# A change to a kernel

A Trainium2 kernel in Tile. Each change is traced through the code before it is run; then its result is given, and at the end why.

## The inputs

From the reference program:

~~~python
D_MODEL = 1024
BATCH = 1
SEQ = 1024
DEPTH = 1
MEM_LEN = 256
EPS = 1e-6
LRU_WIDTH = 512
LRU_BLOCKS = 8
LRU_BLOCK = LRU_WIDTH // LRU_BLOCKS
CONV_WIDTH = 4
LRU_C = 8.0
MLA_HEADS = 8
QK_NOPE = 64
QK_ROPE = 32
QK_HEAD = QK_NOPE + QK_ROPE
V_DIM = 64
Q_LORA = 256
KV_LORA = 128
MLA_WIDTH = MLA_HEADS * V_DIM
ROPE_THETA = 10000.0
Q_BLOCK = 128
MIX_WIDTH = LRU_WIDTH + MLA_WIDTH
OFF_Y = LRU_WIDTH
OFF_CQ = 2 * LRU_WIDTH
OFF_CKV = OFF_CQ + Q_LORA
OFF_KR = OFF_CKV + KV_LORA
IN_COLS = OFF_KR + QK_ROPE
MEM_HEADS = 4
MEM_HEAD_DIM = 128
MEM_WIDTH = MEM_HEADS * MEM_HEAD_DIM
D_FF = 2816
FFN_CONV = 3
kernel_name = "hybrid_rglru_mla_memxattn_convffn_encoder"
~~~

The reference program's inputs, by name, type and shape:

~~~text
x: float32 [1, 1024, 1024]
mem: float32 [1, 256, 1024]
positions: int32 [1, 1024]
attn_norm: float32 [1, 1024]
w_in: float32 [1, 1024, 1440]
lru_conv_w: float32 [1, 2, 4, 512]
lru_conv_b: float32 [1, 2, 512]
lru_w_a: float32 [1, 2, 8, 64, 64]
lru_b_a: float32 [1, 2, 512]
lru_w_i: float32 [1, 2, 8, 64, 64]
lru_b_i: float32 [1, 2, 512]
lru_lambda: float32 [1, 2, 512]
q_a_norm: float32 [1, 256]
w_uq: float32 [1, 256, 768]
kv_a_norm: float32 [1, 128]
w_ukv: float32 [1, 128, 1024]
mla_q_norm: float32 [1, 96]
mla_k_norm: float32 [1, 96]
lru_out_norm: float32 [1, 512]
mla_out_norm: float32 [1, 512]
w_out: float32 [1, 1024, 1024]
mem_attn_norm: float32 [1, 1024]
mem_norm: float32 [1, 1024]
w_mem_q: float32 [1, 1024, 512]
w_mem_kv: float32 [1, 1024, 1024]
mem_q_norm: float32 [1, 128]
mem_k_norm: float32 [1, 128]
w_mem_o: float32 [1, 512, 1024]
ffn_norm: float32 [1, 1024]
w_up: float32 [1, 1024, 5632]
ffn_conv_w: float32 [1, 3, 5632]
ffn_conv_b: float32 [1, 5632]
w_down: float32 [1, 2816, 1024]
~~~

## The kernel

This version passes the check below. Parts that the changes do not touch are left out, as marked.

~~~python
import math
from contextlib import ExitStack
import numpy as np
import concourse.bass as bass
import concourse.tile as tile
from concourse import mybir
from concourse.masks import make_identity
from concourse._compat import with_exitstack
F32 = mybir.dt.float32
F32R = mybir.dt.float32r
I32 = mybir.dt.int32
AF = mybir.ActivationFunctionType
ALU = mybir.AluOpType
AX = mybir.AxisListType
PSUM = bass.MemoryType.PSUM
S = 1024
D = 1024
P = 128
NT = S // P
KD = D // P
LRU = 512
NJ = LRU // P
HEADS = 8
NOPE = 64
ROPE = 32
HALF = ROPE // 2
QKH = NOPE + ROPE
VD = 64
QL = 256
KVL = 128
OFF_CQ = 2 * LRU
LAT = QL + KVL + ROPE
MEM = 256
MH = 4
MHD = 128
MW = MH * MHD
DFF = 2816
NF = DFF // P
EPS = 1e-6
INV_FREQ = [float.fromhex(v) for v in (
# ... lines 41 to 44 left out
def parts(c, bits, n):
    out = []
    for _ in range(n - 1):
        if c == 0.0:
            out.append(0.0)
            continue
        m, e = math.frexp(c)
        h = math.ldexp(round(math.ldexp(m, bits)), e - bits)
        out.append(h)
        c -= h
    out.append(float(np.float32(c)))
    return out
TWO_PI = 2.0 * math.pi
PI_HI = 6.28318530717958647692
TP = parts(PI_HI, 12, 3)
def wrapped(v):
    from decimal import Decimal, getcontext
    getcontext().prec = 60
    tp = Decimal("6.28318530717958647692528676655900576839433879875021164194989")
    r = Decimal(v) % tp
    return float(r - tp if r > tp / 2 else r)
C0 = parts(wrapped(4096), 12, 2)
C1 = parts(wrapped(4096 * 1024), 12, 2)
MAGIC = 12582912.0
@with_exitstack
def trunk_layer(ctx: ExitStack, tc: tile.TileContext, a: dict, out: bass.AP):
    nc = tc.nc
    act, dve, pool, pe = nc.scalar, nc.vector, nc.gpsimd, nc.tensor
    const = ctx.enter_context(tc.tile_pool(name="const", bufs=1))
    big = ctx.enter_context(tc.tile_pool(name="big", bufs=4, side="right", reuse_waits="tile"))
    psA = ExitStack()
    pb2 = psA.enter_context(tc.tile_pool(name="pb2", bufs=2, space=PSUM, reuse_waits="tile"))
    pb1 = psA.enter_context(tc.tile_pool(name="pb1", bufs=4, space=PSUM, reuse_waits="tile"))
    abcd = ExitStack()
    wp = abcd.enter_context(tc.tile_pool(name="wp", bufs=12, reuse_waits="tile"))
    lrs = ExitStack()
    lrup = lrs.enter_context(tc.tile_pool(name="lrup", bufs=1, reuse_waits="tile"))
    ident = const.tile([P, P], F32, name="ident")
    make_identity(nc, ident)
    ones = const.tile([P, 2], F32, name="ones")
    pool.memset(ones, 1.0)
    nhalf = const.tile([P, 16], F32, name="nhalf")
    pool.memset(nhalf, -0.5)
    def f(t):
        return t.bitcast(F32)
    def mm(ps, l, r, start, stop):
        return pe.matmul(ps, lhsT=l, rhs=r, start=start, stop=stop)
    def mm3(ps, lh, ll, rh, rl, start, stop):
        mm(ps, lh, rh, start, False)
        mm(ps, lh, rl, False, False)
        return mm(ps, ll, rh, False, stop)
    def wload(load):
        raw = wp.tile([P, 1024], F32, tag="raw", bufs=2, name="raw")
        load(raw)
        return raw
    def wunit(load, n=1024, gains=None, eng="pool"):
        raw = wload(load)
        return wsplit(raw, n, gains, eng)
    def wsplit(raw, n=1024, gains=None, eng="pool"):
        hi = wp.tile([P, 1024], F32R, tag="w", name="whi")
        lo = wp.tile([P, 1024], F32R, tag="w", name="wlo")
        w = n // len(gains) if gains else n
        for i in range(n // w):
            sl = slice(i * w, (i + 1) * w)
            if eng == "pool":
                if gains:
                    pool.tensor_scalar(raw[:, sl], raw[:, sl], gains[i], 0.0, ALU.mult, ALU.add)
                pool.tensor_scalar(hi[:, sl], raw[:, sl], 1.0, 0.0, ALU.mult, ALU.add)
                pool.tensor_sub(lo[:, sl], raw[:, sl], f(hi)[:, sl])
            elif gains:
                act.activation(hi[:, sl], raw[:, sl], AF.Copy, scale=gains[i])
                dve.scalar_tensor_tensor(lo[:, sl], raw[:, sl], gains[i], f(hi)[:, sl], ALU.mult, ALU.subtract)
            else:
                act.activation(hi[:, sl], raw[:, sl], AF.Copy)
                dve.tensor_sub(lo[:, sl], raw[:, sl], f(hi)[:, sl])
        return hi, lo
    def rsqrt(dst, ss, n):
        pool.tensor_scalar(dst, ss, 1.0 / n, EPS, ALU.mult, ALU.add)
        return pool.tensor_tensor(dst, dst, nhalf[:, :dst.shape[-1]], ALU.pow)
    def pairs(raw, src):
        nc.sync.dma_start(raw.rearrange("p (k c) -> p k c", k=2), src.rearrange("(k p) c -> p k c", p=P))
    w_in = a["w_in"][0]
    def w_in_load(c0):
        def load(raw):
            nc.sync.dma_start(raw.rearrange("p (k c) -> p k c", k=KD),
                              w_in[:, c0:c0 + P].rearrange("(k p) c -> p k c", p=P))
        return wload(load)
    bcs = ExitStack()
    bc = bcs.enter_context(tc.tile_pool(name="bc", bufs=1, reuse_waits="tile"))
    ab = ExitStack()
    tp = ab.enter_context(tc.tile_pool(name="tp", bufs=2, reuse_waits="tile"))
    sm = ab.enter_context(tc.tile_pool(name="sm", bufs=2, reuse_waits="tile"))
    gba = tp.tile([P, D], F32, tag="xr", bufs=2, name="gba")
    xts = []
    for t in range(NT):
        xt = tp.tile([P, D], F32, tag=("xf", "xf", "th0", "th0", "th1", "th1", "th1", "a")[t],
# ... lines 141 to 148 left out
    hT = [[big.tile([P, KD, 512], F32R, tag="big", name=f"hT{h}{s}") for s in range(2)] for h in range(2)]
    scr = lrup.tile([P, NJ, S], F32, tag="lru", name="scr")
    for t in range(NT):
        xt = xts[t]
        ss = sm.tile([P, 1], F32, tag="ss", bufs=4, name="ss")
        act.activation(scr[:, t % 4, :], xt, AF.Square, accum_out=ss)
        rs = sm.tile([P, 1], F32, tag="rs", bufs=4, name="rs")
# ... lines 156 to 162 left out
        for q in range(2):
            ps = pb1.tile([P, 512], F32, tag="b1", name="psx")
# ... lines 165 to 170 left out
    RR = tp.tile([P, 6, P], F32, tag="xr", bufs=2, name="RR")
# ... lines 172 to 175 left out
    def addrows(name, ap, n, w=P):
        r = pos[0]
        rows[name] = r
        pos[0] += n
        nc.sync.dma_start(R1[r:r + n, :w], ap)
# ... lines 181 to 195 left out
    pcols = const.tile([P, P], F32, name="pcols")
    pt = pb1.tile([P, 512], F32, tag="b1", name="ptp")
    pe.transpose(pt[:, :P], R1, ident)
    dve.tensor_copy(pcols, pt[:, :P])
    def col(name, i=0):
        r = rows[name] + i
        return pcols[:, r:r + 1]
    def cols(name, n):
        r = rows[name]
        return pcols[:, r:r + n]
    pool.memset(pcols[NOPE:QKH, rows["q_g"]:rows["q_g"] + 2], 1.0)
    kgs = const.tile([P, 1], F32, name="kgs")
    pool.tensor_scalar(kgs, pcols[:, rows["k_g"]:rows["k_g"] + 1], QKH ** -0.5, 0.0, ALU.mult, ALU.add)
    fcw = const.tile([P, 4 * 44], F32, name="fcw")
# ... lines 210 to 213 left out
    pt = pb1.tile([P, 512], F32, tag="b1", name="ptp2")
# ... lines 215 to 223 left out
    pt = pb1.tile([P, 512], F32, tag="b1", name="ptpos")
    pe.transpose(pt[:, :NT], posf, ident[:NT, :NT])
    posc = const.tile([P, NT], F32, name="posc")
    dve.tensor_copy(posc, pt[:, :NT])
    hb = const.tile([P, 16], F32, name="hb")
    pool.tensor_scalar(hb, cols("b_a", 16), 0.5, 0.0, ALU.mult, ALU.add)
    sp4 = const.tile([P, 16], F32, name="sp4")
# ... lines 231 to 253 left out
    sp2 = const.tile([P, 8], F32, name="sp2")
    pool.tensor_scalar(sp2, sp4[:, :8], 0.5, 0.0, ALU.mult, ALU.add)
    def in_proj(c0):
# ... lines 257 to 260 left out
        ps = pb2.tile([P, S], F32, tag="b2", name="psin")
# ... lines 262 to 268 left out
    lru = lrup.tile([P, NJ, S], F32, tag="lru", name="lru")
    wg = {}
    def gate_unit(jj):
        def load(raw):
            pool.memset(raw, 0.0)
            rv = raw.rearrange("p (j d g c) -> p j d g c", j=2, d=2, g=2)
            for b in range(2):
                for gi, nm in enumerate(("lru_w_a", "lru_w_i")):
                    for d in range(2):
                        nc.sync.dma_start(
                            rv[64 * b:64 * b + 64, :, d, gi, 64 * b:64 * b + 64],
                            a[nm][0, d].rearrange("(j b) p c -> b p j c", b=2)[b][:, 2 * jj:2 * jj + 2, :])
        wg[jj] = wunit(load)
    ssl = const.tile([P, NT], F32, name="ssl")
    ssm = const.tile([P, NT], F32, name="ssm")
    krss = bc.tile([P, NT], F32, name="krss")
    rqC = bc.tile([P, NT, ROPE], F32, name="rqC")
    rqS = bc.tile([P, NT, ROPE], F32, name="rqS")
    krs = bc.tile([P, NT, ROPE], F32, name="krs")
    def group_rs(dst, sq):
        ps = pb1.tile([P, 512], F32, tag="b1", name="pss")
        for t in range(NT):
            pe.matmul(ps[:, 2 * t:2 * t + 2], lhsT=sq[:, t * P:(t + 1) * P], rhs=ones, start=True, stop=True)
        dve.tensor_copy(dst, ps[:, :2 * NT].rearrange("p (t two) -> p t two", two=2)[:, :, 0])
        rsqrt(dst, dst, LRU)
    def xr_stage(j):
        ps = in_proj(j * P)
        xr = tp.tile([P, S + 6], F32, tag="xr", bufs=2, name="xr")
        pool.memset(xr[:, 0:3], 0.0)
        pool.memset(xr[:, S + 3:S + 6], 0.0)
        act.activation(xr[:, 3:S + 3], ps, AF.Copy)
        return xr
    def y_stage(j):
        ps = in_proj(LRU + j * P)
        y = lru[:, j, :]
        act.activation(y, ps, AF.Copy)
        t = tp.tile([P, S], F32, tag="yt", bufs=1, name="yt")
        dve.scalar_tensor_tensor(t, y, 0.044715, y, ALU.mult, ALU.mult)
        dve.scalar_tensor_tensor(t, t, 1.0, y, ALU.add, ALU.mult)
        act.activation(t, t, AF.Tanh, scale=math.sqrt(2.0 / math.pi))
        dve.scalar_tensor_tensor(y, t, 1.0, y, ALU.add, ALU.mult)
    def lru_stage(j, xr):
        hs = []
        for d in range(2):
            i = d * 4 + j
            xf = tp.tile([P, S], F32, tag="xf", name="xf")
# ... lines 315 to 319 left out
            xh = tp.tile([P, S], F32R, tag="th0", name="xh")
            xl = tp.tile([P, S], F32R, tag="th1", bufs=4, name="xl")
# ... lines 322 to 325 left out
            for h in range(2):
                for g in range(2):
                    ps = pb1.tile([P, 512], F32, tag="b1", name="psg")
# ... lines 329 to 332 left out
            thr = tp.tile([P, S], F32, tag="th0", name="thr")
            thi = tp.tile([P, S], F32, tag="th1", bufs=4, name="thi")
# ... lines 335 to 338 left out
            av = tp.tile([P, S], F32, tag="a", name="av")
# ... lines 340 to 349 left out
            else:
                dve.tensor_tensor_scan(h[:, ::-1], av[:, ::-1], thi[:, ::-1], 0.0, ALU.mult, ALU.add)
            hs.append(h)
        pool.tensor_add(hs[0], hs[0], hs[1])
        y = lru[:, j, :]
        dve.scalar_tensor_tensor(y, hs[0], 0.5, y, ALU.mult, ALU.mult)
    wl_ = []
    def lat_units():
        for kk in range(4):
            def load(raw, kk=kk):
                nc.sync.dma_start(raw[:, :2 * LAT].rearrange("p (k c) -> p k c", k=2),
                                  w_in[kk * 2 * P:(kk + 1) * 2 * P, OFF_CQ:OFF_CQ + LAT].rearrange("(k p) c -> p k c", p=P))
            wl_.append(wunit(load, 2 * LAT))
    cns = sm.tile([P, NT, LAT], F32, tag="cns", bufs=1, name="cns")
    def latents(t):
        h, o = t // 4, (t % 4) * P
        ps = pb2.tile([P, S], F32, tag="b2", name="pslat")
        for k in range(KD):
            wh, wl = wl_[k // 2]
            c = (k % 2) * LAT
            mm3(ps[:, :LAT], hT[h][0][:, k, o:o + P], hT[h][1][:, k, o:o + P],
                wh[:, c:c + LAT], wl[:, c:c + LAT], k == 0, k == KD - 1)
        cn = cns[:, t]
        act.activation(cn, ps[:, :LAT], AF.Copy)
        s2 = sm.tile([P, 2], F32, tag="s2", name="s2")
# ... lines 375 to 378 left out
        pool.tensor_tensor(s2, s2, nhalf[:, :2], ALU.pow)
        dve.tensor_scalar(cn[:, :QL], cn[:, :QL], s2[:, 0:1], None, ALU.mult)
        dve.tensor_scalar(cn[:, QL:QL + KVL], cn[:, QL:QL + KVL], s2[:, 1:2], None, ALU.mult)
    def rotated(dst, src, tmp, i, t0, n, nh):
        C = rC[i][:, t0:t0 + n, :].unsqueeze(2).to_broadcast([P, n, nh, ROPE])
        for a_, b_ in ((0, HALF), (HALF, 0)):
            Sb = rS[i][:, t0:t0 + n, a_:a_ + HALF].unsqueeze(2).to_broadcast([P, n, nh, HALF])
            pool.tensor_tensor(tmp[:, :, :, a_:a_ + HALF], src[:, :, :, b_:b_ + HALF], Sb, ALU.mult)
        pool.tensor_tensor(dst, src, C, ALU.mult)
        pool.tensor_add(dst, dst, tmp)
    def rope_tables():
        rtt = tp.tile([P, 8, NT * HALF], F32, tag="yt", bufs=1, name="rtt")
        invf = rtt[:, 7, 64:64 + HALF]
        for i, v in enumerate(INV_FREQ):
            pool.memset(invf[:, i:i + 1], v)
        ang = rtt[:, 6]
# ... lines 395 to 398 left out
        def rint(dst, src, scale):
            dve.tensor_scalar(dst, src, scale, MAGIC, ALU.mult, ALU.add)
            dve.tensor_scalar(dst, dst, -MAGIC, None, ALU.add)
        def reduce2pi(v, tmp):
            rint(tmp, v, 1.0 / TWO_PI)
            for c in TP:
                dve.scalar_tensor_tensor(v, tmp, -c, v, ALU.mult, ALU.add)
# ... lines 406 to 409 left out
        dve.scalar_tensor_tensor(n0, n1, -1024.0, n, ALU.mult, ALU.add)
        dve.tensor_scalar(v1, n1, C1[0], None, ALU.mult)
        dve.tensor_scalar(v0, n0, C0[0], None, ALU.mult)
        for v in (ang, v1, v0):
            reduce2pi(v, tmp)
# ... lines 415 to 420 left out
        dve.tensor_scalar(ang, ang, PI32, -PI32, ALU.min, ALU.max)
        dve.tensor_scalar(v0, ang, -1.0, None, ALU.mult)
        dve.tensor_tensor(v0, v0, ang, ALU.min)
        dve.tensor_scalar(v0, v0, float(np.float32(math.pi / 2)), None, ALU.add)
        act.activation(v1, ang, AF.Sin)
        act.activation(v0, v0, AF.Sin)
        grow = rtt[:, 7, :64].rearrange("p (a b) -> p a b", a=2)
        nc.sync.dma_start(grow[:, 0, :], a["mla_q_norm"][0, NOPE:QKH].partition_broadcast(P))
        nc.sync.dma_start(grow[:, 1, :], a["mla_k_norm"][0, NOPE:QKH].partition_broadcast(P))
        rC, rS = [], []
        for i in range(2):
            if i == 0:
                C, T = rqC, rqS
            else:
                C = krs
                T = sm.tile([P, NT, ROPE], F32, tag="rS", bufs=1, name="rS")
# ... lines 437 to 443 left out
            dve.tensor_mul(T[:, :, HALF:], s3, g1)
            rC.append(C)
            rS.append(T)
        return rC, rS
    xrs = {0: xr_stage(0)}
# ... lines 449 to 466 left out
    for kk in range(2):
        def load(raw, kk=kk):
            nc.sync.dma_start(raw[:, :768], a["w_uq"][0, kk * P:(kk + 1) * P, :])
        wuq.append(wunit(load, 768, [col("qa_g", kk)]))
    wukv = wunit(lambda raw: nc.sync.dma_start(raw, a["w_ukv"][0]), 1024, [col("kva_g")])
    hp = [big.tile([P, 4096], F32, tag="big", name=f"hp{p}") for p in range(4)]
    hq = [t[:, :1536].rearrange("p (t h c) -> p t h c", t=NT, h=2) for t in hp]
    hkv = [t[:, 1536:3584].rearrange("p (t h c) -> p t h c", t=NT, h=2) for t in hp]
    rq, rk, rqk = {}, {}, {}
    half = NT // 2
    def inv_root(r, tmp):
        y, b = tmp
        dve.tensor_scalar(y.bitcast(I32), r.bitcast(I32), 1, None, ALU.logical_shift_right)
        dve.tensor_scalar(y.bitcast(I32), y.bitcast(I32), -1, 0x5f3759df, ALU.mult, ALU.add)
        for k in range(3):
            dve.tensor_tensor(b, r, y, ALU.mult)
            dve.scalar_tensor_tensor(b, b, -0.5, y, ALU.mult, ALU.mult)
            dve.scalar_tensor_tensor(y if k < 2 else r, b, 1.5, y, ALU.add, ALU.mult)
    def head_stats(p, th, tmp):
        if th == 0:
            rqk[p] = bc.tile([P, 2, NT, 2], F32, tag="rqk", bufs=2, name="rqk")
            rq[p], rk[p] = rqk[p][:, 0], rqk[p][:, 1]
        sl = slice(th * half, (th + 1) * half)
        q, kv = hq[p][:, sl], hkv[p][:, sl]
        sk = tmp([P, half, 2, QKH], "sqk")
        act.activation(sk[:, :, :, :NOPE], kv[:, :, :, :NOPE], AF.Square, scale=QKH ** -0.5)
        dve.reduce_sum(rk[p][:, sl], sk[:, :, :, :NOPE], axis=AX.X)
        dve.tensor_tensor(rk[p][:, sl], rk[p][:, sl], krss[:, sl].unsqueeze(2).to_broadcast([P, half, 2]), ALU.add)
        sq = tmp([P, half, 2, QKH], "sqk")
        act.activation(sq, q, AF.Square, scale=QKH ** -0.5)
        dve.reduce_sum(rq[p][:, sl], sq, axis=AX.X)
        dve.tensor_scalar(rq[p][:, sl], rq[p][:, sl], EPS, None, ALU.add)
        qrot = q[:, :, :, NOPE:]
        rotated(qrot, qrot, sq[:, :, :, :ROPE], 0, th * half, half, 2)
    def head_roots(p, th, tmp):
        t32 = tmp([P, 2, 2, half, 2], "t32")
        inv_root(rqk[p][:, :, th * half:(th + 1) * half, :], (t32[:, 0], t32[:, 1]))
    sacc = {}
    def chunks(n=4):
        return [slice(i * S // n, (i + 1) * S // n) for i in range(n)]
    def squares(key, src, first, acc, tmp, last=False):
        if first:
            sacc[key] = acc([P, S], "acc")
            act.activation(sacc[key], src, AF.Square)
        else:
            t = tmp([P, S], "acct")
            act.activation(t, src, AF.Square)
            if last:
                dve.tensor_add(sacc[key], sacc[key], t)
                return
            for c in chunks():
                pool.tensor_add(sacc[key][:, c], sacc[key][:, c], t[:, c])
    def tp_tile(tag, bufs):
        return lambda shape, name: tp.tile(shape, F32, tag=tag, bufs=bufs, name=name)
    mT = [[wp.tile([P, 4, MEM], F32R, tag="w", name="mT") for _ in range(2)]
          for q in range(2)]
    def mem_rows(m):
        mr = tp.tile([P, D], F32, tag="xf", name="mr")
        nc.sync.dma_start(mr, a["mem"][0, m * P:(m + 1) * P, :])
        ss = sm.tile([P, 1], F32, tag="ss", bufs=4, name="ss")
        rs = sm.tile([P, 1], F32, tag="rs", bufs=4, name="rs")
        act.activation(tp.tile([P, D], F32, tag="th1", bufs=4, name="msq"), mr, AF.Square, accum_out=ss)
        rsqrt(rs, ss, D)
        dve.tensor_scalar(mr, mr, rs, None, ALU.mult)
        for q in range(2):
            ps = pb1.tile([P, 512], F32, tag="b1", name="psm")
# ... lines 533 to 539 left out
    for t in range(NT):
        cn = cns[:, t]
        pc = pb1.tile([P, 512], F32, tag="b1", name="psc")
        for i in range(3):
            pe.transpose(pc[:, i * P:(i + 1) * P], cn[:, i * P:(i + 1) * P], ident)
        chl = tp.tile([P, 2, 384], F32R, tag="xr", name="chl")
# ... lines 546 to 548 left out
        pk = pb2.tile([P, 2, 512], F32, tag="b2", name="pk")
# ... lines 550 to 554 left out
        pq = pb2.tile([P, 2, 512], F32, tag="b2", name="pq")
# ... lines 556 to 562 left out
        if t == 0:
            kraw = cns[:, :, QL + KVL:].unsqueeze(2)
            ktmp = tp.tile([P, NT, ROPE], F32, tag="yt", bufs=1, name="ktmp")
# ... lines 566 to 579 left out
    def mem_kv_half(n):
        pkv = [pb1.tile([P, 512], F32, tag="b1", name="pkv") for _ in range(2)]
        for kk in range(4):
            wh, wl = wunit(lambda raw: pairs(raw, a["w_mem_kv"][0, kk * 2 * P:(kk + 1) * 2 * P, n * 512:(n + 1) * 512]),
                           1024, [col("mem_n", 2 * kk), col("mem_n", 2 * kk + 1)], "ad")
            for k2 in range(2):
                k = kk * 2 + k2
                th, tl = mT[k // 4]
                c = k2 * 512
                for m in range(2):
                    with tc.issue_after(last_q.ins):
                        mm3(pkv[m], th[:, k % 4, m * P:(m + 1) * P], tl[:, k % 4, m * P:(m + 1) * P],
                            wh[:, c:c + 512], wl[:, c:c + 512], k == 0, k == KD - 1)
        for m in range(2):
            if n == 0:
                kvr.append(wp.tile([P, 1024], F32, tag="w", name="kvr"))
            act.activation(kvr[m][:, n * 512:(n + 1) * 512], pkv[m], AF.Copy)
    mem_kv_half(0)
    ab.close()
    cs = ExitStack()
    cp = cs.enter_context(tc.tile_pool(name="cp", bufs=2, reuse_waits="tile"))
    mix = {}
    mla_f = {}
    for tag, bufs, n in (("acc", 1, S), ("acct", 1, S), ("mo", 2, S), ("ot", 1, 4 * P), ("vt", 2, S)):
        cp.tile([P, n], F32, tag=tag, bufs=bufs, name=tag)
    def cp_tile(tag):
        return lambda shape, name: cp.tile(shape, F32, tag=tag, bufs=1, name=name)
    later = []
    def to_mix(name, srcs, fast=False):
        m = big.tile([P, 2, 2, S], F32R, tag="big", name=name)
        for i, s in enumerate(srcs):
            if fast:
                act.activation(m[:, 0, i, :], s, AF.Copy)
                dve.tensor_sub(m[:, 1, i, :], s, f(m)[:, 0, i, :])
            else:
                for c in chunks():
                    hi, lo = m[:, 0, i, c], m[:, 1, i, c]
                    later.append(lambda hi=hi, v=s[:, c]: pool.tensor_scalar(hi, v, 1.0, 0.0, ALU.mult, ALU.add))
                    later.append(lambda hi=hi, lo=lo, v=s[:, c]: pool.tensor_sub(lo, v, f(hi)))
        return m
    NQ = HEADS * NT
    vts, kTs, qTs, prs, pTs, pos_ = {}, {}, {}, {}, {}, {}
    def tr96(src, gcol, dst):
        ps = pb1.tile([P, 512], F32, tag="b1", name="ps96")
        for i in range(4):
            pe.transpose(ps[:QKH, i * P:(i + 1) * P], src[:, i, :], ident)
        act.activation(dst[:, 0, :], ps[:QKH, :], AF.Copy, scale=gcol)
        dve.scalar_tensor_tensor(dst[:, 1, :], ps[:QKH, :], gcol, f(dst)[:, 0, :], ALU.mult, ALU.subtract)
    def prep_v(H):
        vt = cp.tile([P, NT, 2, VD], F32R, tag="vt", name="vt")
        v = hkv[H // 2][:, :, H % 2, NOPE:]
        pool.tensor_scalar(vt[:, :, 0, :], v, 1.0, 0.0, ALU.mult, ALU.add)
        for c in (slice(0, half), slice(half, NT)):
            pool.tensor_sub(vt[:, c, 1, :], v[:, c], f(vt)[:, c, 0, :])
        vts[H] = vt
    kns = {}
    def prep_kn(H, th):
        p, hh = H // 2, H % 2
        sl = slice(th * half, (th + 1) * half)
        if th == 0:
            kns[H] = cp.tile([P, NT, QKH], F32, tag="kn", bufs=1, name="kn")
        kn = kns[H][:, sl]
        rb = rk[p][:, sl, hh:hh + 1]
        pool.tensor_tensor(kn[:, :, :NOPE], hkv[p][:, sl, hh, :NOPE], rb.to_broadcast([P, half, NOPE]), ALU.mult)
        pool.tensor_tensor(kn[:, :, NOPE:], krs[:, sl], rb.to_broadcast([P, half, ROPE]), ALU.mult)
    def prep_k(H, n):
        if n == 0:
            kTs[H] = cp.tile([QKH, 2, S], F32R, tag="kT", name="kT")
        tr96(kns[H][:, n * 4:n * 4 + 4], kgs[:QKH], kTs[H][:, :, n * 512:(n + 1) * 512])
    def prep_q(H, n):
        qTs[H, n] = cp.tile([QKH, 2, 512], F32R, tag="qT", name="qT")
        tr96(hq[H // 2][:, n * 4:n * 4 + 4, H % 2, :], col("q_g")[:QKH], qTs[H, n])
    def scores(s):
# ... lines 653 to 655 left out
        psS = pb2.tile([P, S], F32, tag="b2", name="psS")
# ... lines 657 to 659 left out
        st = cp.tile([P, 4], F32, tag="st", bufs=4, name="st")
        dve.tensor_reduce(st[:, 0:1], psS, AX.X, ALU.max, negate=True)
        r = rq[H // 2][:, i, H % 2:H % 2 + 1]
        dve.tensor_scalar(st[:, 1:2], st[:, 0:1], r, None, ALU.mult)
        pr = cp.tile([P, S], F32, tag="pr", bufs=3, name="pr")
        act.activation(pr, psS, AF.Exp, bias=st[:, 1:2], scale=r, accum_out=st[:, 2:3])
# ... lines 666 to 669 left out
    def turn(s):
        qi = s % 2
        if qi == 0:
            pTs[s // 2] = [[wp.tile([P, 4, 2 * P], F32R, tag="w", name="pT") for _ in range(2)] for _ in range(2)]
        pr = prs.pop(s)
        for n in range(2):
            ps = pb1.tile([P, 512], F32, tag="b1", name="psT")
# ... lines 677 to 682 left out
    def values(u, part):
# ... lines 684 to 686 left out
        if part == 0:
            pos_[u] = pb1.tile([P, 512], F32, tag="b1", name="po")
        po = pos_[u][:, :2 * P]
        th, tl = pTs[u][part]
        for k in range(4):
            mm(po, vt[:, part * 4 + k], th[:, k, :], part == 0 and k == 0, False)
            mm(po, vt[:, part * 4 + k], tl[:, k, :], False, part == 1 and k == 3)
        if part == 0:
            return
        if qq == 0 and hh == 0:
            mla_f[p] = cp.tile([P, S], F32, tag="mo", bufs=2, name="mo")
        mo = mla_f[p]
        ot = cp.tile([P, 2, 2 * P], F32, tag="ot", bufs=1, name="ot")[VD * hh:VD * hh + VD]
# ... lines 700 to 722 left out
    for s in range(NQ + 2):
# ... lines 724 to 728 left out
        if s >= 2:
            values((s - 2) // 2, s % 2)
        with tc.issue_after(scaled[min(s + 1, NQ - 1)].ins):
            for fn in later[:2]:
                fn()
        del later[:2]
        if H + 1 < HEADS:
# ... lines 736 to 743 left out
            if i == 3:
                prep_q(H + 1, 0)
            if H % 2 == 0 and H + 2 < HEADS and i in (0, 1):
                head_stats(H // 2 + 1, i, cp_tile("acct"))
                head_roots(H // 2 + 1, i, cp_tile("acct"))
# ... lines 749 to 751 left out
    mkv = lrup.tile([P, 4096], F32R, tag="lru", name="mkv")
    mkT = mkv[:, :2048].rearrange("p (s h m) -> p s h m", s=2, h=MH)
    mv = mkv[:, 2048:].rearrange("p (s m c) -> p s m c", s=2, m=2)
    cs.close()
    bcs.close()
    xps = ExitStack()
    xp = xps.enter_context(tc.tile_pool(name="xp", bufs=NT, side="right", reuse_waits="tile"))
    ds_ = ExitStack()
    dp = ds_.enter_context(tc.tile_pool(name="dp", bufs=1, reuse_waits="tile"))
    x2 = [xp.tile([P, D], F32, tag="x2", name=f"x2_{t}") for t in range(NT)]
    for t in range(NT):
        x2_load = nc.sync.dma_start(x2[t], a["x"][0, t * P:(t + 1) * P, :])
    def mixpart(k):
        m = mix[("lru0", "lru1", "mla0", "mla1")[k // 2]]
        return m[:, 0, k % 2, :], m[:, 1, k % 2, :]
    def w_out_unit(half, kk):
        g = "lru_g" if kk < 2 else "mla_g"
        return wunit(lambda raw: pairs(raw, a["w_out"][0, kk * 2 * P:(kk + 1) * 2 * P, half * 512:(half + 1) * 512]),
                     1024, [col(g, (kk % 2) * 2), col(g, (kk % 2) * 2 + 1)], "ad")
    def out_proj(half, t, wo, groups=(0, 1), wide=False):
        for grp in groups:
            if wide:
                ps = pb2.tile([P, S], F32, tag="b2", name="psPw")[:, :512]
            else:
                ps = pb1.tile([P, 512], F32, tag="b1", name="psP")
            for k in range(4):
                kk = grp * 4 + k
                mh, ml = mixpart(kk)
                wh, wl = wo[kk // 2]
                c = (kk % 2) * 512
                mm3(ps, mh[:, t * P:(t + 1) * P], ml[:, t * P:(t + 1) * P], wh[:, c:c + 512], wl[:, c:c + 512],
                    k == 0, k == 3)
            xs = x2[t][:, half * 512:(half + 1) * 512]
            r = (ssl, ssm)[grp][:, t:t + 1]
            added.append(dve.scalar_tensor_tensor(xs, ps, r, xs, ALU.mult, ALU.add))
    added = []
    last_rs = []
    def normed(src, gb):
        ns = dp.tile([P, 2], F32, tag="nss", bufs=2, name="nss")
        ss, rs = ns[:, 0:1], ns[:, 1:2]
        xs = dp.tile([P, D], F32, tag="xs", bufs=2, name="nxs")
        act.activation(xs, src, AF.Square, accum_out=ss)
        last_rs.append(rsqrt(rs, ss, D))
        if gb is None:
            dve.tensor_scalar(xs, src, rs, None, ALU.mult)
        else:
            dve.scalar_tensor_tensor(xs, src, rs, gb, ALU.mult, ALU.mult)
        return xs
    def turned(xs, dst, o):
        for q in range(2):
            ps = pb1.tile([P, 512], F32, tag="b1", name="psn")
            for k in range(4):
                kk = q * 4 + k
                pe.transpose(ps[:, k * P:(k + 1) * P], xs[:, kk * P:(kk + 1) * P], ident)
            pv = ps.rearrange("p (k c) -> p k c", k=4)
            dh, dl = dst(q)
            dh = dh[:, :, o:o + P]
            act.activation(dh, pv, AF.Copy)
            dve.tensor_sub(dl[:, :, o:o + P], pv, f(dh))
    def headnorm(ps):
        s4 = dp.tile([P, MH], F32, tag="s4", bufs=2, name="s4")
        qn = dp.tile([P, MW], F32, tag="qn", bufs=2, name="qn")
        act.activation(qn, ps, AF.Square)
        dve.reduce_sum(s4, qn.rearrange("p (h c) -> p h c", c=MHD), axis=AX.X)
        rsqrt(s4, s4, MHD)
        dve.tensor_tensor(qn.rearrange("p (h c) -> p h c", c=MHD), ps.rearrange("p (h c) -> p h c", c=MHD),
                          s4.unsqueeze(2).to_broadcast([P, MH, MHD]), ALU.mult)
        return qn
    def headT(qn, g, dh, dl):
        pt = pb1.tile([P, 512], F32, tag="b1", name="pst")
        for h in range(MH):
            pe.transpose(pt[:, h * P:(h + 1) * P], qn[:, h * P:(h + 1) * P], ident)
        pv = pt.rearrange("p (h c) -> p h c", h=MH)
        act.activation(dh, pv, AF.Copy, scale=g)
        dve.scalar_tensor_tensor(dl, pv, g, f(dh), ALU.mult, ALU.subtract)
    wo = [w_out_unit(0, kk) for kk in range(2)]
    for t in range(5):
        out_proj(0, t, wo, (0,), t < 2)
    with tc.issue_after(added[2].ins):
        group_rs(ssm, sacc["mla"])
    with tc.issue_after(x2_load.ins):
        wo += [w_out_unit(0, kk) for kk in range(2, 4)]
    for t in range(5, NT):
        out_proj(0, t, wo, (0,))
        out_proj(0, t - 5, wo, (1,))
    for t in range(NT - 5, NT):
        out_proj(0, t, wo, (1,))
    with tc.issue_after(x2_load.ins):
        wo = [w_out_unit(1, kk) for kk in range(4)]
    kn = []
    with tc.issue_after(added[-6].ins):
        for m in range(2):
            kn.append(headnorm(kvr[m][:, :512]))
            pool.tensor_scalar(mv[:, 0, m, :], kvr[m][:, 512:], 1.0, 0.0, ALU.mult, ALU.add)
            pool.tensor_sub(mv[:, 1, m, :], kvr[m][:, 512:], f(mv)[:, 0, m, :])
    mqg = const.tile([P, 1], F32, name="mqg")
    pool.tensor_scalar(mqg, col("mq_g"), MHD ** -0.5, 0.0, ALU.mult, ALU.add)
    wmq, wmo = [], []
    def wmq_unit(kk):
        wmq.append(wunit(lambda raw: pairs(raw, a["w_mem_q"][0, kk * 2 * P:(kk + 1) * 2 * P, :]), 1024,
                         [col("mema_n", 2 * kk), col("mema_n", 2 * kk + 1)], "ad"))
    def wmo_unit(kk):
        wmo.append(wunit(lambda raw: nc.sync.dma_start(raw, a["w_mem_o"][0, kk * P:(kk + 1) * P, :]), eng="ad"))
    nxs, hT2s, mqs, qTs2, prs2, pTs2, oTs = {}, {}, {}, {}, {}, {}, {}
    def m1a(t):
        nxs[t] = normed(x2[t], None)
    def m1b(t):
        if t % 2 == 0:
            hT2s[t // 2] = big.tile([P, 2, KD, 2 * P], F32R, tag="big", name="hT2")
        hT2, o = hT2s[t // 2], (t % 2) * P
        turned(nxs.pop(t), lambda q: (hT2[:, 0, q * 4:q * 4 + 4], hT2[:, 1, q * 4:q * 4 + 4]), o)
    def m1c(t):
        hT2, o = hT2s[t // 2], (t % 2) * P
        ps = pb1.tile([P, 512], F32, tag="b1", name="psq")
        for k in range(KD):
            wh, wl = wmq[k // 2]
            c = (k % 2) * 512
            mm3(ps, hT2[:, 0, k, o:o + P], hT2[:, 1, k, o:o + P], wh[:, c:c + 512], wl[:, c:c + 512],
                k == 0, k == KD - 1)
        mqs[t] = headnorm(ps)
    def m2a(t):
        qT2 = dp.tile([P, 2, MH, P], F32R, tag="qT2", name="qT2")
        headT(mqs.pop(t), mqg, qT2[:, 0], qT2[:, 1])
        psS = pb2.tile([P, MH, MEM], F32, tag="b2", name="psMS")
        for h in range(MH):
            mm3(psS[:, h, :], qT2[:, 0, h, :], qT2[:, 1, h, :], mkT[:, 0, h, :], mkT[:, 1, h, :], True, True)
        st = dp.tile([P, 3, MH], F32, tag="mst", bufs=2, name="mst")
        dve.tensor_reduce(st[:, 0, :], psS, AX.X, ALU.max, negate=True)
        pr = dp.tile([P, MH, MEM], F32, tag="pr", name="mpr")
# ... lines 881 to 884 left out
        for h in range(MH):
            dve.tensor_scalar(pr[:, h, :], pr[:, h, :], st[:, 2, h:h + 1], None, ALU.mult)
        prs2[t] = pr
    def m2b(t):
        if t % 2 == 0:
            pTs2[t // 2] = big.tile([P, 2, 2, MH, 2 * P], F32R, tag="big", name="mpT")
        pT, o, pr = pTs2[t // 2], (t % 2) * P, prs2.pop(t)
        for m in range(2):
            ps = pb1.tile([P, 512], F32, tag="b1", name="psmT")
            for h in range(MH):
                pe.transpose(ps[:, h * P:(h + 1) * P], pr[:, h, m * P:(m + 1) * P], ident)
            pv = ps.rearrange("p (h c) -> p h c", h=MH)
            dh = pT[:, 0, m, :, o:o + P]
            act.activation(dh, pv, AF.Copy)
            dve.tensor_sub(pT[:, 1, m, :, o:o + P], pv, f(dh))
    def m2c(u):
        pT = pTs2.pop(u)
        oT = dp.tile([P, 2, MH, 2 * P], F32R, tag="oT", bufs=2, name="oT")
        for hb_ in range(2):
            po = pb1.tile([P, 512], F32, tag="b1", name="pmo")
# ... lines 905 to 914 left out
    def memo(t):
        oT, o = oTs[t // 2], (t % 2) * P
        for half in range(2):
            ps = pb1.tile([P, 512], F32, tag="b1", name="psmo")
            for h in range(MH):
                wh, wl = wmo[h]
                mm3(ps, oT[:, 0, h, o:o + P], oT[:, 1, h, o:o + P],
                    wh[:, half * 512:(half + 1) * 512], wl[:, half * 512:(half + 1) * 512], h == 0, h == MH - 1)
            xs = x2[t][:, half * 512:(half + 1) * 512]
            dve.tensor_add(xs, xs, ps)
    h3 = [[None, None], [None, None]]
    def m3(t):
        h = t // 4
        if t % 4 == 0:
            h3[h] = [big.tile([P, KD, 512], F32R, tag="big", name=f"h3{h}{s}") for s in range(2)]
        xs = normed(x2[t], gbf)
        turned(xs, lambda q: (h3[h][0][:, q * 4:q * 4 + 4], h3[h][1][:, q * 4:q * 4 + 4]), (t % 4) * P)
    out_proj(1, 0, wo)
    for m in range(2):
# ... lines 934 to 952 left out
    for t in range(2, NT):
# ... lines 954 to 959 left out
        m2b(t - 2)
        if t >= 4 and t % 2 == 0:
            m2c(t // 2 - 2)
        if t == 4:
# ... lines 964 to 971 left out
    gbf = dp.tile([P, D], F32, tag="qT2", name="gbf")
    nc.sync.dma_start(gbf, a["ffn_norm"][0].partition_broadcast(P))
    memo(1)
    m2c(2)
# ... lines 976 to 990 left out
    m3(7)
    ds_.close()
    dram = ctx.enter_context(tc.tile_pool(name="dram", bufs=1, space=bass.MemoryType.DRAM))
    x2d = dram.tile([NT, P, D], F32, name="x2d")
    actd = dram.tile([NF, P, S], F32, name="actd")
    for t in range(NT):
        nc.sync.dma_start(x2d[t], x2[t])
    xps.close()
    psA.close()
    lrs.close()
    psF = ExitStack()
    pf = psF.enter_context(tc.tile_pool(name="pf", bufs=4, space=PSUM, reuse_waits="tile"))
    fs = ExitStack()
    tps = ExitStack()
    tpl = tps.enter_context(tc.tile_pool(name="tpl", bufs=3, side="right", reuse_waits="tile"))
    fp = fs.enter_context(tc.tile_pool(name="fp", bufs=1, reuse_waits="tile"))
    HK = KD // 2
    PLAIN = 2
    def banks():
        return pf.tile([P, S], F32, tag="bank", name="bank")
    def block(r, c):
        return [h3[c][i][:, r * HK:(r + 1) * HK, :] for i in range(2)]
    B11, B12, B21, B22 = block(0, 0), block(0, 1), block(1, 0), block(1, 1)
    T1 = B12
    def tnew(name):
        t = tpl.tile([P, 2, HK, 512], F32R, tag="T", name=name)
        return [t[:, 0], t[:, 1]]
    T2, T3, T4 = tnew("T2"), tnew("T3"), tnew("T4")
    def tmpf(name, tag=None, dt=F32):
        return fp.tile([P, 512], dt, tag=tag or name, name=name)
    def put(dst, k, v):
        act.activation(dst[0][:, k, :], v, AF.Copy)
        dve.tensor_sub(dst[1][:, k, :], v, f(dst[0])[:, k, :])
    t1s = []
    def combos(k):
        ps = banks()
        for o, x, y in ((0, B12, B11), (512, B22, B12)):
            dst = ps[:, o:o + 512]
            mm(dst, idr[:, 0], x[0][:, k, :], True, False)
            mm(dst, idr[:, 0], x[1][:, k, :], False, False)
            mm(dst, idr[:, 1], y[0][:, k, :], False, False)
            mm(dst, idr[:, 1], y[1][:, k, :], False, True)
        t1 = tmpf("t1", ("p1", "u2", "u3", "th")[k])
        t1s.append(t1)
        act.activation(t1, ps[:, :512], AF.Copy)
        put(T3, k, ps[:, 512:])
        t2 = tmpf("t2", "S1")
        dve.tensor_sub(t2, f(B22[0])[:, k, :], t1)
        dve.tensor_add(t2, t2, f(B22[1])[:, k, :])
        put(T2, k, t2)
        t4 = tmpf("t4", "S2")
        dve.tensor_sub(t4, f(B21[0])[:, k, :], t2)
        dve.tensor_add(t4, t4, f(B21[1])[:, k, :])
        put(T4, k, t4)
    idr = fp.tile([P, 2, P], F32R, name="idr")
    act.activation(idr[:, 0], ident, AF.Copy)
    act.activation(idr[:, 1], ident, AF.Copy, scale=-1.0)
    def up_load(i, s_):
        raw = (wp.tile([P, S], F32, tag="raw", bufs=2, name="rw") if s_ == 0 else
               fp.tile([P, S], F32, tag="rw", bufs=2, name="rw"))
        c0 = s_ * DFF + i * P
        nc.sync.dma_start(raw.rearrange("p (k c) -> p k c", k=KD),
                          a["w_up"][0, :, c0:c0 + P].rearrange("(k p) c -> p k c", p=P))
        return raw
    def conv(i, s_, ps):
        jj = s_ * NF + i
        g = fp.tile([P, S], F32, tag=("g", "u")[s_], name="gu")
        act.activation(g, ps, AF.Identity, bias=fcv[:, 3, jj:jj + 1], scale=fcv[:, 1, jj:jj + 1])
        dve.scalar_tensor_tensor(g[:, 1:], ps[:, :S - 1], fcv[:, 0, jj:jj + 1], g[:, 1:], ALU.mult, ALU.add)
        dve.scalar_tensor_tensor(g[:, :S - 1], ps[:, 1:], fcv[:, 2, jj:jj + 1], g[:, :S - 1], ALU.mult, ALU.add)
        return g
    def gate(i, g, u):
        th = fp.tile([P, S], F32, tag="th", name="th")
        act.activation(th, g, AF.Tanh, scale=0.5)
        dve.scalar_tensor_tensor(g, th, 1.0, g, ALU.add, ALU.mult)
        dve.tensor_mul(th, g, u)
        nc.sync.dma_start(actd[i], th)
    raws = {}
    def prep(i):
        if i >= NF:
            return [], {}
        rg, ru = raws.pop(i)
        A11, A12, A21, A22 = rg[:, :512], rg[:, 512:], ru[:, :512], ru[:, 512:]
        w, S_ = {}, {}
        def split(name, src, eng):
            def go():
                v = src() if callable(src) else src
                o = w[name] = wp.tile([P, 1024], F32R, tag="w", name="wop")
                act.activation(o[:, :512], v, AF.Copy)
                eng.tensor_sub(o[:, 512:], v, f(o)[:, :512])
            return go
        def summed(j, op, x, y):
            def go():
                S_[j] = tmpf(f"S{j}")
                op(S_[j], x() if callable(x) else x, y() if callable(y) else y)
            return go
        steps = [split("11", A11, dve),
                 summed(1, pool.tensor_add, A21, A22), summed(2, pool.tensor_sub, lambda: S_[1], A11),
                 split("2", lambda: S_[2], dve), split("1", lambda: S_[1], pool),
                 summed(3, pool.tensor_sub, A11, A21), split("3", lambda: S_[3], pool),
                 split("12", A12, dve),
                 summed(4, pool.tensor_sub, A12, lambda: S_[2]), split("4", lambda: S_[4], pool),
                 split("22", A22, dve)]
        return steps, w
    def prod(ps, w, b, first):
        for k in range(HK):
            wh, wl = w[:, k * P:(k + 1) * P], w[:, 512 + k * P:512 + (k + 1) * P]
            bh, bl = b[0][:, k, :], b[1][:, k, :]
            pe.matmul(ps, lhsT=wh, rhs=bh, start=first and k == 0, stop=False, skip_group_check=True)
            pe.matmul(ps, lhsT=wh, rhs=bl, start=False, stop=False, skip_group_check=True)
            pe.matmul(ps, lhsT=wl, rhs=bh, start=False, stop=k == HK - 1, skip_group_check=True)
    def run(steps, n):
        for _ in range(min(n, len(steps))):
            steps.pop(0)()
    def load_pair(i):
        if i < NF:
            raws[i] = (up_load(i, 0), up_load(i, 1))
    def up_plain(i, nxt):
        raw = raws.pop(i)
        gu = []
        for s_ in range(2):
            wh, wl = wsplit(raw[s_])
            ps = banks()
            for c in (1, 0):
                for k in range(KD):
                    mm3(ps[:, c * 512:(c + 1) * 512], wh[:, k * P:(k + 1) * P], wl[:, k * P:(k + 1) * P],
                        h3[c][0][:, k, :], h3[c][1][:, k, :], k == 0, k == KD - 1)
            gu.append(conv(i, s_, ps))
            for k in range((2 * i + s_) * HK // (2 * PLAIN), (2 * i + s_ + 1) * HK // (2 * PLAIN)):
                combos(k)
        gate(i, *gu)
    def up_fast(i, w, nxt):
        G, U = banks(), banks()
        a_, c_, b_, d_ = G[:, :512], G[:, 512:], U[:, :512], U[:, 512:]
        p1, u2, u3 = tmpf("p1"), tmpf("u2"), tmpf("u3")
        prod(a_, w["11"], B11, True)
        act.activation(p1, a_, AF.Copy)
        run(nxt, 1)
        prod(b_, w["2"], T2, True)
        dve.tensor_add(u2, b_, p1)
        run(nxt, 2)
        prod(c_, w["1"], T1, True)
        run(nxt, 2)
        prod(b_, w["3"], T3, False)
        dve.tensor_add(u3, b_, p1)
        dve.tensor_add(d_, c_, u3)
        run(nxt, 2)
        prod(a_, w["12"], B21, False)
        run(nxt, 1)
        prod(c_, w["4"], B22, False)
        dve.tensor_add(c_, c_, u2)
        g = conv(i, 0, G)
        run(nxt, 2)
        prod(b_, w["22"], T4, False)
        dve.tensor_add(b_, b_, p1)
        u = conv(i, 1, U)
        run(nxt, len(nxt))
        gate(i, g, u)
    with tc.issue_after(last_rs[-6].ins):
        load_pair(0)
    load_pair(1)
    for i in range(PLAIN):
        up_plain(i, None)
        load_pair(i + 2)
    nxt, w = prep(PLAIN)
    run(nxt, 4)
    for k in range(HK):
        put(T1, k, t1s[k])
    run(nxt, len(nxt))
    for i in range(PLAIN, NF):
        load_pair(i + 2)
        nxt, w2 = prep(i + 1)
        up_fast(i, w, nxt)
        w = w2
    tps.close()
    dn = ExitStack()
    dq = dn.enter_context(tc.tile_pool(name="dq", bufs=3, side="right", reuse_waits="tile"))
    def down_in(s_, k):
        o = k % 2
        ar = tmpf("ar", ("S1", "S2")[o])
        nc.sync.dma_start(ar, actd[k, :, s_ * 512:(s_ + 1) * 512])
        ah, al = tmpf("ah", ("S3", "S4")[o], F32R), tmpf("al", ("u2", "u3")[o], F32R)
        act.activation(ah, ar, AF.Copy)
        dve.tensor_sub(al, ar, f(ah))
        wh, wl = wunit(lambda raw: nc.sync.dma_start(raw, a["w_down"][0, k * P:(k + 1) * P, :]), eng="ad")
        return ah, al, wh, wl
    def down_mm(ps, t, k, ops):
        ah, al, wh, wl = ops
        for half in range(2):
            mm3(ps[:, half * 512:(half + 1) * 512], ah[:, t * P:(t + 1) * P], al[:, t * P:(t + 1) * P],
                wh[:, half * 512:(half + 1) * 512], wl[:, half * 512:(half + 1) * 512], k == 0, k == NF - 1)
    for s_ in range(2):
        pss = [banks() for _ in range(4)]
        ops = [down_in(s_, 0), down_in(s_, 1)]
        for ts in ((0, 1), (2, 3)):
            for k in range(2):
                for t in ts:
                    down_mm(pss[t], t, k, ops[k])
        xr_ = []
        for k in range(2, NF):
            ops = down_in(s_, k)
            for t in range(4):
                down_mm(pss[t], t, k, ops)
            if k >= NF - 5 and len(xr_) < 4:
                xt = dq.tile([P, D], F32, tag="xr", bufs=6, name="xr2")
                nc.sync.dma_start(xt, x2d[s_ * 4 + len(xr_)])
                xr_.append(xt)
        for t in range(4):
            for half in range(2):
                xs = xr_[t][:, half * 512:(half + 1) * 512]
                dve.tensor_add(xs, xs, pss[t][:, half * 512:(half + 1) * 512])
                r0 = (s_ * 4 + t) * P
                nc.sync.dma_start(out[0, r0:r0 + P, half * 512:(half + 1) * 512], xs)
    dn.close()
    fs.close()
    psF.close()
    abcd.close()
_INS = ['x', 'mem', 'positions', 'attn_norm', 'w_in', 'lru_conv_w', 'lru_conv_b', 'lru_w_a', 'lru_b_a',
        'lru_w_i', 'lru_b_i', 'lru_lambda', 'q_a_norm', 'w_uq', 'kv_a_norm', 'w_ukv', 'mla_q_norm',
        'mla_k_norm', 'lru_out_norm', 'mla_out_norm', 'w_out', 'mem_attn_norm', 'mem_norm', 'w_mem_q',
        'w_mem_kv', 'mem_q_norm', 'mem_k_norm', 'w_mem_o', 'ffn_norm', 'w_up', 'ffn_conv_w', 'ffn_conv_b',
        'w_down']
def kernel(**inputs):
    import concourse.bacc as bacc
    from concourse.bass_utils import run_bass_kernel_spmd
    nc = bacc.Bacc("TRN2", target_bir_lowering=False, num_devices=1)
    arrays, args = {}, {}
    for name in _INS:
        arr = np.ascontiguousarray(inputs[name])
        arrays[f"in_{name}"] = arr
        args[name] = nc.dram_tensor(f"in_{name}", arr.shape, mybir.dt.from_np(arr.dtype), kind="ExternalInput").ap()
    out = nc.dram_tensor("out", (1, S, D), F32, kind="ExternalOutput").ap()
    with tile.TileContext(nc, schedule_with_timeline_sim=True) as tc:
        trunk_layer(tc, args, out)
    r = run_bass_kernel_spmd(nc, [arrays], core_ids=[0])
    return r.results[0]["out"]
~~~

## The check

Each version is built for the chip and then run in the instruction-level simulator with its race detector on. The run must end, and the outputs must be finite and agree with the reference within bounds. A version can fail by a data race, a semaphore race, a deadlock, NaN or inf, wrong values, a read of memory that it has not written, or a refusal by the build. The simulator fills memory that was never written with NaN and refuses most reads of bytes that still belong to an earlier tile. Tile gives a tile its slot at its first write; tiles of one tag take their slots in the order in which the code first writes them, while other ready work may be reordered; a deadlock over slots is found when the kernel is built.

## Change 1, to the kernel above

~~~diff
--- before.py
+++ after.py
@@ -1105,11 +1105,10 @@
     def load_pair(i):
         if i < NF:
             raws[i] = (up_load(i, 0), up_load(i, 1))
-    def up_plain(i, nxt):
-        raw = raws.pop(i)
+    def up_plain(i, w):
         gu = []
         for s_ in range(2):
-            wh, wl = wsplit(raw[s_])
+            wh, wl = w[s_]
             ps = banks()
             for c in (1, 0):
                 for k in range(KD):
@@ -1118,13 +1117,15 @@
             gu.append(conv(i, s_, ps))
             for k in range((2 * i + s_) * HK // (2 * PLAIN), (2 * i + s_ + 1) * HK // (2 * PLAIN)):
                 combos(k)
-        gate(i, *gu)
-    def up_fast(i, w, nxt):
+        return i, gu[0], gu[1]
+    def up_fast(i, w, nxt, last):
         G, U = banks(), banks()
         a_, c_, b_, d_ = G[:, :512], G[:, 512:], U[:, :512], U[:, 512:]
         p1, u2, u3 = tmpf("p1"), tmpf("u2"), tmpf("u3")
         prod(a_, w["11"], B11, True)
         act.activation(p1, a_, AF.Copy)
+        if last is not None:
+            gate(*last)
         run(nxt, 1)
         prod(b_, w["2"], T2, True)
         dve.tensor_add(u2, b_, p1)
@@ -1145,62 +1146,87 @@
         dve.tensor_add(b_, b_, p1)
         u = conv(i, 1, U)
         run(nxt, len(nxt))
-        gate(i, g, u)
-    with tc.issue_after(last_rs[-6].ins):
-        load_pair(0)
-    load_pair(1)
-    for i in range(PLAIN):
-        up_plain(i, None)
-        load_pair(i + 2)
-    nxt, w = prep(PLAIN)
-    run(nxt, 4)
-    for k in range(HK):
-        put(T1, k, t1s[k])
-    run(nxt, len(nxt))
-    for i in range(PLAIN, NF):
-        load_pair(i + 2)
-        nxt, w2 = prep(i + 1)
-        up_fast(i, w, nxt)
-        w = w2
-    tps.close()
-    dn = ExitStack()
-    dq = dn.enter_context(tc.tile_pool(name="dq", bufs=3, side="right", reuse_waits="tile"))
-    def down_in(s_, k):
+        return i, g, u
+    def down_load(s_, k):
+        ar = tmpf("ar", ("S1", "S2")[k % 2])
+        nc.sync.dma_start(ar, actd[k, :, s_ * 512:(s_ + 1) * 512])
+        return ar, wload(lambda raw: nc.sync.dma_start(raw, a["w_down"][0, k * P:(k + 1) * P, :]))
+    def down_split(k, loaded):
+        ar, raw = loaded
         o = k % 2
-        ar = tmpf("ar", ("S1", "S2")[o])
-        nc.sync.dma_start(ar, actd[k, :, s_ * 512:(s_ + 1) * 512])
         ah, al = tmpf("ah", ("S3", "S4")[o], F32R), tmpf("al", ("u2", "u3")[o], F32R)
         act.activation(ah, ar, AF.Copy)
         dve.tensor_sub(al, ar, f(ah))
-        wh, wl = wunit(lambda raw: nc.sync.dma_start(raw, a["w_down"][0, k * P:(k + 1) * P, :]), eng="ad")
-        return ah, al, wh, wl
+        return (ah, al) + tuple(wsplit(raw, eng="ad"))
     def down_mm(ps, t, k, ops):
         ah, al, wh, wl = ops
         for half in range(2):
             mm3(ps[:, half * 512:(half + 1) * 512], ah[:, t * P:(t + 1) * P], al[:, t * P:(t + 1) * P],
                 wh[:, half * 512:(half + 1) * 512], wl[:, half * 512:(half + 1) * 512], k == 0, k == NF - 1)
-    for s_ in range(2):
-        pss = [banks() for _ in range(4)]
-        ops = [down_in(s_, 0), down_in(s_, 1)]
-        for ts in ((0, 1), (2, 3)):
-            for k in range(2):
-                for t in ts:
-                    down_mm(pss[t], t, k, ops[k])
-        xr_ = []
-        for k in range(2, NF):
-            ops = down_in(s_, k)
+    man = ExitStack()
+    with tc.issue_after(last_rs[-6].ins):
+        load_pair(0)
+        w0 = [wsplit(r) for r in raws.pop(0)]
+    man.enter_context(tc.manual_schedule())
+    load_pair(1)
+    load_pair(2)
+    w1 = [wsplit(r) for r in raws.pop(1)]
+    gate(*up_plain(0, w0))
+    load_pair(3)
+    nxt, w = prep(PLAIN)
+    run(nxt, 1)
+    last = up_plain(1, w1)
+    for k in range(HK):
+        put(T1, k, t1s[k])
+    run(nxt, len(nxt))
+    loaded = {}
+    for i in range(PLAIN, NF):
+        nxt, w2 = prep(i + 1)
+        if i == NF - 1:
+            loaded[0] = down_load(0, 0)
+        last = up_fast(i, w, nxt, last)
+        load_pair(i + 2)
+        w = w2
+    gate(*last)
+    tps.close()
+    dn = ExitStack()
+    dq = dn.enter_context(tc.tile_pool(name="dq", bufs=3, side="right", reuse_waits="tile"))
+    order_ = [(s_, k) for s_ in range(2) for k in range(NF)]
+    xr_ = {}
+    def put_out(s_, t):
+        for half in range(2):
+            xs = xr_[s_, t][:, half * 512:(half + 1) * 512]
+            dve.tensor_add(xs, xs, pss[s_][t][:, half * 512:(half + 1) * 512])
+            r0 = (s_ * 4 + t) * P
+            nc.sync.dma_start(out[0, r0:r0 + P, half * 512:(half + 1) * 512], xs)
+    pss = {}
+    loaded[1] = down_load(*order_[1])
+    ready = {0: down_split(0, loaded.pop(0))}
+    for n, (s_, k) in enumerate(order_):
+        if k == 0:
+            pss[s_] = [banks() for _ in range(4)]
+        if n + 1 < len(order_):
+            ready[n + 1] = down_split(order_[n + 1][1], loaded.pop(n + 1))
+        if n + 2 < len(order_):
+            loaded[n + 2] = down_load(*order_[n + 2])
+        if 10 <= k < 14:
+            xt = xr_[s_, k - 10] = dq.tile([P, D], F32, tag="xr", bufs=6, name="xr2")
+            nc.sync.dma_start(xt, x2d[s_ * 4 + k - 10])
+        if k == 1:
+            for t in (0, 1):
+                down_mm(pss[s_][t], t, 1, ready[n])
+            for kk in (0, 1):
+                for t in (2, 3):
+                    down_mm(pss[s_][t], t, kk, ready[n - 1 + kk])
+        else:
+            for t in range(2 if k == 0 else 4):
+                down_mm(pss[s_][t], t, k, ready[n])
+        if k != 0:
+            ready = {m: v for m, v in ready.items() if m > n}
+        if k == NF - 1:
             for t in range(4):
-                down_mm(pss[t], t, k, ops)
-            if k >= NF - 5 and len(xr_) < 4:
-                xt = dq.tile([P, D], F32, tag="xr", bufs=6, name="xr2")
-                nc.sync.dma_start(xt, x2d[s_ * 4 + len(xr_)])
-                xr_.append(xt)
-        for t in range(4):
-            for half in range(2):
-                xs = xr_[t][:, half * 512:(half + 1) * 512]
-                dve.tensor_add(xs, xs, pss[t][:, half * 512:(half + 1) * 512])
-                r0 = (s_ * 4 + t) * P
-                nc.sync.dma_start(out[0, r0:r0 + P, half * 512:(half + 1) * 512], xs)
+                put_out(s_, t)
+    man.close()
     dn.close()
     fs.close()
     psF.close()
~~~

### Trace

1. The hunks in order.
 - `up_plain(i, w)` takes ready splits and returns `i, gu[0], gu[1]`. It no longer gates.
 - `up_fast(..., last)` calls `gate(*last)` after the `p1` copy and returns its own `i, g, u`. Tags: `g`, `u`, `th`.
 - `down_in` becomes `down_load` (tags S1/S2, `raw`) and `down_split` (S3/S4, u2/u3, two `w` tiles).
 - The up driver splits pair 0 under `issue_after`, enters `tc.manual_schedule()`, splits pair 1 early, loads pairs 2 and 3, and runs one step of `prep(2)` before `up_plain(1)`.
 - In the fast loop, `load_pair(i + 2)` moves behind `up_fast`, and `down_load(0, 0)` precedes the last `up_fast`.
 - The down driver is a 44-entry list that splits one entry ahead and loads two ahead. `put_out` ends each half.

2. Are raw tiles live beyond their two buffers? Pairs 0 and 1 fill both slots of `raw` and `rw`. Pair 2 needs pair 0's slots, whose readers are the `w0` splits, written earlier. Pair 3 needs pair 1's, read by the `w1` splits, also earlier. In trip i=2, `prep(3)` pops pair 3, which is present, and its steps run inside `up_fast(2)`. `load_pair(4)` then takes pair 2's slots, read by the finished `prep(2)` steps. At i=20 `prep(21)` pops pair 21, loaded after `up_fast(19)`. At i=21 `prep(22)` returns `[], {}`. Every key exists.

3. Do the twelve `w` slots suffice in written order? `w0` and `w1` take 8, and the `11` split of pair 2 is the ninth. The other six splits follow `up_plain(1)`, when all eight plain tiles have had their last matmul. Inside `up_fast(i)`, seven operands are held and new ones come as 11, 2, 1, 3, 12, 4, 22. The twelfth tile is `12`. The thirteenth, `4`, needs one release, and `prod(a_, w["11"], ...)` was issued long before. The count closes.

4. Can postponing the gate overwrite `g` or `u`, each with one buffer? Gate 0 runs directly after `up_plain(0)`, before the convs of plain 1. Plain 1's pair is read by `gate(*last)` in `up_fast(2)`, ahead of that call's `conv(i, 0, G)`. The last pair is gated after the loop. A middle trip, i=10, gates 9 before conv 10. No crossing appears.

5. What about `th`, shared by gate and `t1s[3]`? Gate 0 writes it and stores it by DMA. `combos(3)` in `up_plain(1)` then takes the slot. `put(T1, 3, t1s[3])` reads it before `up_fast(2)` calls gate 1. The old gate 1 stood between `combos(3)` and that put in the code; the new order removes the crossing. `p1`, `u2` and `u3` are likewise read by the puts before `up_fast(2)` writes them.

6. Does the early `run(nxt, 1)` touch S1 or S2 while `combos` use them? Step one is only `split("11", A11, dve)`, a `w` tile. S1 first appears in step two, after `combos(3)` is written. T1 overwrites B12 only after plain 1's matmuls and all combos in the code, and Tile tracks the write-after-read.

7. PSUM: `pf` has four two-bank slots. `up_plain` alternates its output and a combos tile, each drained by conv or by the copies and put before the fifth is asked for. G and U take two slots and are drained by conv. The inserted gate touches no PSUM, and PE order within a, b, c and the start flags are unchanged.

8. First down trips. `down_load(0, 0)` takes S1, whose last reader was in `prep(21)`, run in `up_fast(20)`. `actd[0]` was stored by gate 0. `loaded[1]` uses S2. `down_split(0)` writes S3 and u2. n=0: `down_split(1)` writes S4 and u3, load 2 takes S1 after its read, and PE does k=0 for t=0,1.

9. n=1 is suspicious: `down_split(2)` writes a new `ah` in S3 and `al` in u2, one buffer each, yet `down_mm(pss[s_][t], t, kk, ready[n - 1 + kk])` with kk=0 still reads entry 0 in those slots, later in the code. Can this overwrite? The new tile is separate, and Tile orders its first write after the old tile's last accessor, so no stale read follows.

10. Is it then a deadlock? Under kept order, ACT stops at `act.activation(ah, ar, AF.Copy)` until PE finishes entry 0 for t=3. PE's work before that point is t=0,1 at k=1 and t=2,3 at k=0. It needs splits 0 and 1, already issued on ACT and DVE, and banks 2 and 3 of `pss[0]`, drained by convs of earlier fast trips. None needs split 2. DVE waits behind ACT at `al`, again on nothing PE needs. Engine by engine there is no cycle. If `manual_schedule` forced one global order for slot grants, S3 could never be granted. The Trainium skill does state that each engine has its own instruction stream.

11. Middle and second half. n=2: split 3 takes S4, whose readers all lie in n=1. From there entries alternate cleanly. n=22 reads k=0 from S3 and starts `pss[1]`, whose slots are freed by `put_out(0, t)`, written at n=21. n=23 repeats the crossing: PE for t=2,3 needs `put_out` on DVE, which stands before the waiting `al` of entry 24. No cycle. The filter `if k != 0` keeps `ready[22]` for n=23.

12. Output tiles: eight `xr2` in six buffers. The seventh, at k=12 of the second half, needs a store from n=21, earlier on the same queue. `dq` opens after the last reader of T4. Accumulation starts with k=0 and stops with k=21 for every t, so values are unchanged. The new operands are SBUF tiles on Pool, ACT and DVE; no Pool instruction reads PSUM.

13. Does `w0` under `issue_after` close a cycle? Its Pool splits follow an earlier Pool `rsqrt`, and that one does not depend on them. Some of m2a, m2c and other parts are left out, but none is changed.

14. The riskiest new access is split 2 into S3/u2 ahead of the remaining reads of entry 0. Tile's release wait protects the data, and PE's operands from splits 0 and 1 keep it live. The printed lines show no fault; the doubt left is how the manual order grants slots. The forecast is a pass, with a build-time slot deadlock as the main alternative.

Verdict before the run: it passes the check (chance of passing: 60 in 100).

### Result

The version passed the check.

## Why change 1 passed

A near version deadlocked:

~~~text
DeadlockException: Deadlock detected!
Tile t2_7596 (needed by I-7597, InstTensorTensor from kernel.py::1038) is waiting for a slot of tag 'S1' of pool 'fp' (bufs=1); all of that tag's slots are held by S1_7528.
If the tiles on a line above must be live at the same time, raise bufs= for their tag or give some of them another tag.
  line 1250, in kernel: with tile.TileContext(nc, schedule_with_timeline_sim=True) as tc:
~~~

From that version to this one:

~~~diff
--- before.py
+++ after.py
@@ -1118,5 +1118,5 @@
             for k in range((2 * i + s_) * HK // (2 * PLAIN), (2 * i + s_ + 1) * HK // (2 * PLAIN)):
                 combos(k)
-        gate(i, *gu)
+        return i, gu[0], gu[1]
     def up_fast(i, w, nxt, last):
         G, U = banks(), banks()
@@ -1172,14 +1172,13 @@
     load_pair(2)
     w1 = [wsplit(r) for r in raws.pop(1)]
-    up_plain(0, w0)
+    gate(*up_plain(0, w0))
     load_pair(3)
     nxt, w = prep(PLAIN)
-    run(nxt, 2)
-    up_plain(1, w1)
+    run(nxt, 1)
+    last = up_plain(1, w1)
     for k in range(HK):
         put(T1, k, t1s[k])
     run(nxt, len(nxt))
     loaded = {}
-    last = None
     for i in range(PLAIN, NF):
         nxt, w2 = prep(i + 1)
~~~

The easiest place to break is `run(nxt, 1)` before `last = up_plain(1, w1)`. It runs only `split("11", A11, dve)`, which takes a `w` tile. Tag S1 has one buffer, and `combos(2)` and `combos(3)` inside `up_plain(1)` need it for `t2 = tmpf("t2", "S1")`.

The near version had `run(nxt, 2)`, so `summed(1, ...)` took S1 first. Its message names that: `t2_7596` waits for a slot held by `S1_7528`. The readers of that tile, `summed(2, ...)` and `split("1", ...)`, run in `run(nxt, len(nxt))`, after `up_plain(1)`. The ACT read in `split("1", ...)` stands behind `put(T2, k, t2)`, which needs the very `t2` that cannot be written. That closes the cycle. The held slot comes from the message; the path through ACT is inferred from the code order, taken to be kept under `tc.manual_schedule()`.

Moving the gate out of `up_plain` likely removes a second cycle, not run alone: the near version's second gate would take `th` while `t1s[3]` held it, with `put(T1, k, t1s[k])` still to come on ACT.

On a chip. No chip run of this version is shown, and a pass in the simulator leaves that open.

The trace in hindsight. The forecast was right. Step 6 decided it: the early run covers only `split("11", A11, dve)`, and "S1 first appears in step two, after `combos(3)` is written". Step 5 closes the `th` crossing, by gating the second pair only in `up_fast(2)`. Step 14 ranked the S3/u2 crossing as riskiest, while the nearest observed break was S1. The result settles the doubt in steps 10 and 14: the split of entry 2, issued before the last reads of entry 0, builds and runs, so `manual_schedule` did not turn that crossing into a deadlock. Step 10's "one global order for slot grants" was an open guess about the builder. Step 13 touched left-out parts but did not rest on them.

To carry over. When a manual schedule moves steps of the next iteration ahead of a stage, check each single-buffer tag they take: the old tile's remaining readers must not sit behind an instruction that waits for that tag's next tile.
